# A change to a kernel

A Trainium2 kernel in Tile for eight cores. Each change is traced through the code before it is run; then its result is given, and at the end why.

## The inputs

From the reference program:

~~~python
D_MODEL = 1024
BATCH = 1
SEQ = 256
DEPTH = 2
HEAD_DIM = 64
N_GROUP_HEADS = D_MODEL // (4 * HEAD_DIM)
N_SB_HEADS = N_GROUP_HEADS
N_GLA_HEADS = N_GROUP_HEADS
N_DIL_HEADS = N_GROUP_HEADS
N_FOX_HEADS = N_GROUP_HEADS
N_MIX_HEADS = N_SB_HEADS + N_GLA_HEADS + N_DIL_HEADS + N_FOX_HEADS
GLA_KEY_DIM = HEAD_DIM // 2
GLA_GATE_RANK = 16
GLA_GATE_TAU = 16.0
GLA_CHUNK = 16
DIL_PAIRS = ((128, 1), (512, 4), (2048, 16))
DIL_BLOCK = 128
Q_BLOCK = 128
PEER_HEADS = 8
PEER_N_KEYS = 128
PEER_N_EXPERTS = PEER_N_KEYS * PEER_N_KEYS
PEER_QUERY_DIM = 256
PEER_TOPK = 16
PEER_TOKEN_BLOCK = 128
NORM_EPS = 1e-6
GROUP_W = N_GROUP_HEADS * HEAD_DIM
GLA_QK_W = N_GLA_HEADS * GLA_KEY_DIM
IN_SPLITS = (GROUP_W, GROUP_W, GROUP_W,
             GLA_QK_W, GLA_QK_W, GROUP_W, GROUP_W, GLA_GATE_RANK,
             GROUP_W, GROUP_W, GROUP_W,
             GROUP_W, GROUP_W, GROUP_W, N_FOX_HEADS)
PROJ_W = sum(IN_SPLITS)
_drawn_inputs = setup_float32
def setup_float32(seed: int = 0) -> dict:
    key = jax.random.key(0)
    ks = jax.random.split(key, 14)
    f32 = jnp.float32
    x = jax.random.normal(ks[0], (BATCH, SEQ, D_MODEL), f32)
    norm_mix_g = 1.0 + 0.02 * jax.random.normal(ks[1], (DEPTH, D_MODEL), f32)
    w_in = jax.random.normal(ks[2], (DEPTH, D_MODEL, PROJ_W), f32) * D_MODEL ** -0.5
    w_gla_up = jax.random.normal(ks[3], (DEPTH, GLA_GATE_RANK, GLA_QK_W), f32) * GLA_GATE_RANK ** -0.5
    b_gla = 0.1 * jax.random.normal(ks[4], (DEPTH, GLA_QK_W), f32)
    b_fox = 3.0 + 0.1 * jax.random.normal(ks[5], (DEPTH, N_FOX_HEADS), f32)
    head_norm_g = 1.0 + 0.02 * jax.random.normal(ks[6], (DEPTH, N_MIX_HEADS, HEAD_DIM), f32)
    w_out = jax.random.normal(ks[7], (DEPTH, N_MIX_HEADS * HEAD_DIM, D_MODEL), f32) * (N_MIX_HEADS * HEAD_DIM) ** -0.5
    norm_ffn_g = 1.0 + 0.02 * jax.random.normal(ks[8], (DEPTH, D_MODEL), f32)
    w_peer_q = jax.random.normal(ks[9], (DEPTH, D_MODEL, PEER_HEADS * PEER_QUERY_DIM), f32) * D_MODEL ** -0.5
    peer_sub_keys = jax.random.normal(ks[10], (DEPTH, PEER_HEADS, 2, PEER_N_KEYS, PEER_QUERY_DIM // 2), f32) * (PEER_QUERY_DIM // 2) ** -0.5
    peer_u = jax.random.normal(ks[11], (DEPTH, PEER_N_EXPERTS, D_MODEL), f32) * D_MODEL ** -0.5
    peer_v = 0.25 * jax.random.normal(ks[12], (DEPTH, PEER_N_EXPERTS, D_MODEL), f32)
    norm_final_g = 1.0 + 0.02 * jax.random.normal(ks[13], (D_MODEL,), f32)
    return {'x': x, 'norm_mix_g': norm_mix_g, 'w_in': w_in, 'w_gla_up': w_gla_up, 'b_gla': b_gla,
            'b_fox': b_fox, 'head_norm_g': head_norm_g, 'w_out': w_out, 'norm_ffn_g': norm_ffn_g,
            'w_peer_q': w_peer_q, 'peer_sub_keys': peer_sub_keys, 'peer_u': peer_u, 'peer_v': peer_v,
            'norm_final_g': norm_final_g}
def setup_float32(seed=0):
    import zlib
    import numpy as np
    out = dict(_drawn_inputs(seed))
    spreads = {}
    factors = {'b_gla': 3.005, 'norm_ffn_g': 2.881, 'norm_final_g': 2.754}
    for name, (base, spread) in spreads.items():
        noise = np.random.default_rng([zlib.crc32(name.encode()), seed]).standard_normal(out[name].shape)
        drawn = base * np.exp(spread * noise) if base else spread * noise
        out[name] = jnp.asarray(drawn.astype(out[name].dtype))
    for name, factor in factors.items():
        out[name] = (out[name] * factor).astype(out[name].dtype)
    return out
def setup_inputs():
    return {k: jnp.asarray(v).astype(jnp.bfloat16) for k, v in setup_float32(0).items()}
~~~

## The kernel

This version passes the check below. Parts that the changes do not touch are left out, as marked.

~~~python
from contextlib import ExitStack
import concourse.bass as bass
from concourse import mybir
from concourse.kernels.custom_comms import mesh
AX = ("core_a", "core_b", "hbm")
F16 = mybir.dt.float16
BF = mybir.dt.bfloat16
F32 = mybir.dt.float32
U32 = mybir.dt.uint32
I32 = mybir.dt.int32
A = mybir.AluOpType
ACT = mybir.ActivationFunctionType
XX = mybir.AxisListType.X
GROUPS = [list(range(8))]
NEG = -1.0e30
EPS = 1e-6
def input_shard_spec():
    return {
        "w_gla_up": (None, None, ("core_a", "core_b")),
        "b_gla": (None, ("core_a", "core_b")),
        "b_fox": (None, ("core_a", "core_b")),
        "w_peer_q": (None, None, AX),
        "peer_sub_keys": (None, AX, None, None, None),
        "peer_u": (None, AX, None),
        "peer_v": (None, AX, None),
    }
K1, K2, Q1, Q2, VV, RR, GQ, GK, FF, NC_ = 0, 128, 208, 336, 400, 656, 720, 848, 976, 1104
def kernel(tc, ins, outs):
    nc = tc.nc
    V, S, G, T = nc.vector, nc.scalar, nc.gpsimd, nc.tensor
    pid = nc.partition_id()
    hd = nc.snap(pid // 2, min_val=0, max_val=3) if hasattr(nc, "snap") else pid // 2
    qb = nc.snap(pid % 2, min_val=0, max_val=1) if hasattr(nc, "snap") else pid % 2
    with ExitStack() as st:
        cst = st.enter_context(tc.sbuf_pool(name="cst", bufs=1))
        sb = st.enter_context(tc.sbuf_pool(name="sb", bufs=1))
        ps = st.enter_context(tc.psum_pool(name="ps", bufs=6))
# ... lines 38 to 40 left out
        TABLE = "natural_log_exp_and_others"
        def bank(dt=F32, n=512):
            return ps.tile([128, n], dt, tag="b", name="b")
        xin = sb.tile([128, 2, 1024], BF, tag="fr", name="xin")
        nc.sync.dma_start(out=xin[:], in_=ins["x"][0].rearrange("(a p) d -> p a d", p=128))
        def load_win(l):
            w = sb.tile([128, 8, NC_], BF, tag="win", name="win")
            src = ins["w_in"][l].rearrange("(a p) c -> p a c", p=128)
            def ld(dst, col, width, stride):
                nc.sync.dma_start(out=w[:, :, dst:dst + width], in_=src[:, :, bass.ds(hd * stride + col, width)])
            ld(K1, 256, 64, 64)
            ld(K1 + 64, 1808, 64, 64)
            ld(K2, 2576, 64, 64)
            nc.sync.dma_start(out=w[:, :, K2 + 64:K2 + 80], in_=src[:, :, 1536:1552])
            ld(Q1, 0, 64, 64)
            ld(Q1 + 64, 1552, 64, 64)
            ld(Q2, 2320, 64, 64)
            ld(VV, 512, 64, 64)
            ld(VV + 64, 1024, 64, 64)
            ld(VV + 128, 2064, 64, 64)
            ld(VV + 192, 2832, 64, 64)
            ld(RR, 1280, 64, 64)
            ld(GQ, 768, 32, 32)
            ld(GK, 896, 32, 32)
            ld(FF, 3088, 1, 1)
            for r in range(1, 4):
                G.tensor_copy(out=w[:, :, GQ + 32 * r:GQ + 32 * r + 32], in_=w[:, :, GQ:GQ + 32])
                G.tensor_copy(out=w[:, :, GK + 32 * r:GK + 32 * r + 32], in_=w[:, :, GK:GK + 32])
            G.tensor_copy(out=w[:, :, FF + 1:FF + 128], in_=w[:, :, FF:FF + 1].to_broadcast([128, 8, 127]))
            return w
        gl = cst.tile([40, 128], BF, name="gl")
        nc.scalar.dma_start(out=gl[0:16, :], in_=ins["norm_mix_g"][:, :].flatten().rearrange("(a p) -> a p", p=128))
        nc.scalar.dma_start(out=gl[16:32, :], in_=ins["norm_ffn_g"][:, :].flatten().rearrange("(a p) -> a p", p=128))
        nc.scalar.dma_start(out=gl[32:40, :], in_=ins["norm_final_g"][:].rearrange("(a p) -> a p", p=128))
        wup = cst.tile([128, 2, 32], BF, name="wup")
        nc.scalar.dma_start(out=wup[64:80], in_=ins["w_gla_up"][:, :, :].rearrange("l r k -> r l k"))
        brow = cst.tile([128, 2, 33], BF, name="brow")
        nc.scalar.dma_start(out=brow[64:65, :, 0:32], in_=ins["b_gla"][:, :].unsqueeze(0))
        nc.scalar.dma_start(out=brow[64:65, :, 32:33], in_=ins["b_fox"][:, :].unsqueeze(0))
        hgr = cst.tile([128, 2, 4, 64], BF, name="hgr")
        for l in range(2):
            nc.scalar.dma_start(
                out=hgr[:, l],
                in_=ins["head_norm_g"][l].rearrange("(y h) c -> h y c", y=4)[bass.ds(hd, 1)].to_broadcast([128, 4, 64]),
            )
        win = [load_win(0), None]
        def load_wo(l):
            w = sb.tile([128, 4, 2, 1024], BF, tag="win", name="wo")
            src = ins["w_out"][l].rearrange("(a b h c) n -> b c h a n", a=2, b=2, h=4, c=64)
            for b in range(2):
                for a in range(2):
                    nc.sync.dma_start(out=w[64 * b:64 * b + 64, :, a, :], in_=src[b][:, :, a, :])
            return w
        def load_wq(l):
            w = sb.tile([128, 8, 256], BF, tag="wq", name="wq")
            nc.sync.dma_start(out=w[:], in_=ins["w_peer_q"][l].rearrange("(a p) c -> p a c", p=128))
            k = sb.tile([128, 2, 128], BF, tag="ky", name="ky")
            nc.sync.dma_start(out=k[:], in_=ins["peer_sub_keys"][l, 0].rearrange("c n d -> n c d"))
            return w, k
        wq, ky = load_wq(0)
        un = {}
        uTs = {}
        d0 = cst.tile([128, 128], F32, name="d0")
        G.iota(d0[:], pattern=[[-1, 128]], base=0, channel_multiplier=1, allow_small_or_imprecise_dtypes=True)
        idb = cst.tile([128, 128], BF, name="idb")
        V.tensor_scalar(out=idb[:], in0=d0[:], scalar1=0.0, scalar2=None, op0=A.is_equal)
        idh = cst.tile([128, 128], F16, name="idh")
        V.tensor_scalar(out=idh[:], in0=d0[:], scalar1=0.0, scalar2=None, op0=A.is_equal)
        onb = cst.tile([128, 256], BF, name="onb")
        V.memset(onb[:], 1.0)
        iof = cst.tile([128, 128], F16, name="iof")
        G.iota(iof[:], pattern=[[1, 128]], base=0, channel_multiplier=0, allow_small_or_imprecise_dtypes=True)
        ep1 = cst.tile([128, 1], F32, name="ep1")
        V.memset(ep1[:], 1024.0 * EPS)
        ep2 = cst.tile([128, 1], F32, name="ep2")
        V.memset(ep2[:], EPS)
        io16 = cst.tile([128, 16], F16, name="io16")
        V.tensor_copy(out=io16[:], in_=iof[:, 0:16])
        blk = cst.tile([128, 128], F16, name="blk")
        bl = sb.tile([128, 128], F32, tag="co", name="bl")
        bl2 = sb.tile([128, 128], F32, tag="eq", name="bl2")
        G.iota(bl[:], pattern=[[-16, 8], [0, 16]], base=0, channel_multiplier=1, allow_small_or_imprecise_dtypes=True)
        V.tensor_scalar(out=bl2[:], in0=bl[:], scalar1=0.0, scalar2=None, op0=A.is_ge)
        V.scalar_tensor_tensor(out=blk[:], in0=bl[:], scalar=15.0, in1=bl2[:], op0=A.is_le, op1=A.mult)
        S.preload_act_table_set(TABLE)
        pg = bank(BF, 1024)
        T.transpose(pg[:, 0:40], gl[:], idb[0:40, 0:40])
        g32 = cst.tile([128, 40], F32, name="g32")
        V.tensor_scalar(out=g32[:], in0=pg[:, 0:40], scalar1=32.0, scalar2=None, op0=A.mult)
        xT = sb.tile([128, 8, 256], F32, tag="xT", bufs=2, name="xT")
        for a in range(2):
            pt = bank(BF, 1024)
            for d in range(8):
                T.transpose(pt[:, 128 * d:128 * d + 128], xin[:, a, 128 * d:128 * d + 128], idb[:])
            (V.tensor_copy if a else S.copy)(
                out=xT[:, :, 128 * a:128 * a + 128], in_=pt[:].rearrange("p (d t) -> p d t", d=8))
        dl2 = sb.tile([128, 2, 256], F32, tag="gab", name="dl2")
        G.iota(dl2[:], pattern=[[128, 2], [-1, 256]], base=0, channel_multiplier=1, allow_small_or_imprecise_dtypes=True)
        dl = sb.tile([128, 256], F32, tag="zs", name="dl")
        V.tensor_copy(out=dl[:], in_=dl2[:, bass.ds(qb, 1), :].rearrange("p a s -> p (a s)"))
        mS = cst.tile([128, 256], F32, name="mS")
        V.tensor_scalar(out=mS[:], in0=dl[:], scalar1=0.0, scalar2=NEG, op0=A.is_le, op1=A.mult)
        mF = cst.tile([128, 256], F32, name="mF")
        V.tensor_scalar(out=mF[:], in0=dl[:], scalar1=0.0, scalar2=NEG, op0=A.is_lt, op1=A.mult)
        dp = sb.tile([128, 256], F32, tag="zF", name="dp")
        V.tensor_scalar(out=dp[:], in0=dl[:], scalar1=0.0, scalar2=None, op0=A.max)
        c1 = sb.tile([128, 256], F32, tag="zD", name="c1")
        V.tensor_scalar(out=c1[:], in0=dp[:], scalar1=128.0, scalar2=None, op0=A.is_le)
        di = sb.tile([128, 256], I32, tag="cum", name="di")
        V.tensor_copy(out=di[:], in_=dp[:])
        for r in (3, 15):
            c2 = sb.tile([128, 256], F32, tag="sa", name="c2")
            di2 = sb.tile([128, 256], I32, tag="cs", name="di2")
            V.tensor_scalar(out=di2[:], in0=di[:], scalar1=r, scalar2=None, op0=A.bitwise_and)
            V.tensor_scalar(out=c2[:], in0=di2[:], scalar1=0.0, scalar2=None, op0=A.is_equal)
            V.tensor_tensor(out=c1[:], in0=c1[:], in1=c2[:], op=A.add)
        cz = sb.tile([128, 256], F32, tag="bF", name="cz")
        V.tensor_scalar(out=cz[:], in0=c1[:], scalar1=0.0, scalar2=NEG, op0=A.is_equal, op1=A.mult)
        V.tensor_scalar(out=c1[:], in0=c1[:], scalar1=1.0, scalar2=None, op0=A.max)
        mD = cst.tile([128, 256], F32, name="mD")
        S.activation(out=mD[:], in_=c1[:], func=ACT.Ln)
        V.tensor_tensor(out=cz[:], in0=cz[:], in1=mF[:], op=A.add)
        V.tensor_tensor(out=mD[:], in0=mD[:], in1=cz[:], op=A.add)
        sl4 = cst.tile([128, 4], F32, name="sl4")
        for h in range(4):
            V.memset(sl4[:, h:h + 1], -(2.0 ** (-2.0 * (h + 1))))
        slp = cst.tile([128, 1], F32, name="slp")
        V.tensor_copy(out=slp[:], in_=sl4[:, bass.ds(hd, 1)])
        V.scalar_tensor_tensor(out=mD[:], in0=dp[:], scalar=slp[:], in1=mD[:], op0=A.mult, op1=A.add)
        ks2 = sb.tile([128, 2, 2, 128], F32, tag="gmn", name="ks2")
        G.iota(ks2[:], pattern=[[128, 2], [-128, 2], [1, 128]], base=0, channel_multiplier=-1,
               allow_small_or_imprecise_dtypes=True)
        mG = cst.tile([128, 2, 128], F32, name="mG")
        V.tensor_scalar(out=mG[:], in0=ks2[:, bass.ds(qb, 1)].rearrange("p a b t -> p (a b) t"), scalar1=0.0,
                        scalar2=None, op0=A.is_ge)
        mq = cst.tile([128, 2, 4, 16], F32, name="mq")
        V.memset(mq[:], 0.0)
        for g in range(4):
            V.memset(mq[32 * g:32 * g + 32, :, g, :], 32.0 ** -0.5)
        ones = cst.tile([128, 512], F32, name="ones")
        V.memset(ones[:], 1.0)
        rst = cst.tile([128, 2, 256], F32, name="rst")
        V.memset(rst[:], 1.0)
        V.memset(rst[:, 1, 0:1], 0.0)
        wup4 = cst.tile([128, 2, 4, 32], BF, name="wup4")
        br4 = cst.tile([128, 2, 2, 128], BF, name="br4")
        for l in range(2):
            V.tensor_copy(out=wup4[64:80, l], in_=wup[64:80, l].unsqueeze(1).to_broadcast([16, 4, 32]))
            V.tensor_copy(out=br4[64:65, l, 0].rearrange("p (r k) -> p r k", r=4),
                          in_=brow[64:65, l, 0:32].unsqueeze(1).to_broadcast([1, 4, 32]))
            V.tensor_copy(out=br4[64:65, l, 1], in_=brow[64:65, l, 32:33].to_broadcast([1, 128]))
        def load_u(l, i):
            u = sb.tile([128, 1024], BF, tag="un", bufs=4, name="un")
            nc.sync.dma_start(out=u[:], in_=ins["peer_u"][l, i * 128:i * 128 + 128])
            un[l, i] = u
        def flip_u(uT, l, i, act_only):
            pt = bank(BF, 1024)
            u = un.pop((l, i))
            for d in range(8):
                T.transpose(pt[:, 128 * d:128 * d + 128], u[:, 128 * d:128 * d + 128], idb[:])
            (V.tensor_copy if i % 2 and not act_only else S.copy)(out=uT[:, i].rearrange("p d e -> p (d e)"), in_=pt[:])
        def flips(l, n, act_only=False):
            if l > 1:
                return
            if l not in uTs:
                uTs[l] = [sb.tile([128, 16, 8, 128], BF, tag="uT", name="uT"), 0]
            uT, i0 = uTs[l]
            for i in range(i0, min(16, i0 + n)):
                flip_u(uT, l, i, act_only)
                if i + 4 < 16:
                    load_u(l, i + 4)
            uTs[l][1] = i0 + n
        def load_v(l):
            v = sb.tile([128, 16, 1024], BF, tag="vn", name="vn")
            for c in range(4):
                nc.sync.dma_start(
                    out=v[:, 4 * c:4 * c + 4],
                    in_=ins["peer_v"][l, c * 512:c * 512 + 512].rearrange("(i j) d -> j i d", j=128))
            return v
        def rms(x, gi, n=256):
            sq = sb.tile([128, 8, n], BF, tag="sq", name="sq")
            S.activation(out=sq[:, 0:4], in_=x[:, 0:4], func=ACT.Square)
            V.tensor_tensor(out=sq[:, 4:8], in0=x[:, 4:8], in1=x[:, 4:8], op=A.mult)
            pss = bank()
            for d in range(8):
                T.matmul(pss[:, 0:n], lhsT=onb[:, 0:128], rhs=sq[:, d], start=d == 0, stop=d == 7)
            rs = sb.tile([128, n], F32, tag="rs", name="rs")
            S.activation(out=rs[:], in_=pss[:, 0:n], func=ACT.Ln, bias=ep1[:])
            S.activation(out=rs[:], in_=rs[:], func=ACT.Exp, scale=-0.5)
            return rs
        def sumsq(pss, sq, x, dd):
            S.activation(out=sq[:, 2 * dd:2 * dd + 2], in_=x[:, 2 * dd:2 * dd + 2], func=ACT.Square)
            def mm():
                for d in (2 * dd, 2 * dd + 1):
                    T.matmul(pss[:, 0:256], lhsT=onb[:, 0:128], rhs=sq[:, d], start=d == 0, stop=d == 7)
            return mm
        def apply_norm(x, pss, gi):
            rs = sb.tile([128, 256], F32, tag="rs", name="rs")
            S.activation(out=rs[:], in_=pss[:, 0:256], func=ACT.Ln, bias=ep1[:])
            S.activation(out=rs[:], in_=rs[:], func=ACT.Exp, scale=-0.5)
            h = sb.tile([128, 8, 256], F16, tag="h", name="h")
            for d in range(8):
                V.scalar_tensor_tensor(out=h[:, d], in0=x[:, d], scalar=g32[:, gi + d:gi + d + 1], in1=rs[:],
                                       op0=A.mult, op1=A.mult)
            return h
        def norm(x, gi, piece=None):
            sq = sb.tile([128, 8, 256], BF, tag="sq", name="sq")
            pss = bank()
            for dd in range(4):
                if piece is not None:
                    piece(dd)
                sumsq(pss, sq, x, dd)()
            return apply_norm(x, pss, gi)
        def t64(tag, n=256, dt=F32, bufs=1):
            return sb.tile([128, n], dt, tag=tag, bufs=bufs, name=tag)
        def mixer(l, h, w, hook):
            hq = sb.tile([128, 8, 128], F16, tag="hq", name="hq")
            V.tensor_copy(out=hq[:], in_=h[:, :, bass.ds(qb * 128, 128)])
            def proj(out, col, m, rhs):
                for d in range(8):
                    T.matmul(out, lhsT=w[:, d, col:col + m], rhs=rhs[:, d], start=d == 0, stop=d == 7)
            pk2, pk1, pgk = bank(), bank(), bank()
            pgf = ps2.tile([128, 2, 512], F32, tag="g2", name="g2")
            for d in range(8):
                T.matmul(pk2[0:80, 0:256], lhsT=w[:, d, K2:K2 + 80], rhs=h[:, d], start=d == 0, stop=d == 7)
                T.matmul(pgf[:, 1, 0:256], lhsT=w[:, d, FF:FF + 128], rhs=h[:, d], start=d == 0, stop=False)
                T.matmul(pk1[:, 0:256], lhsT=w[:, d, K1:K1 + 128], rhs=h[:, d], start=d == 0, stop=d == 7)
                T.matmul(pgk[:, 0:256], lhsT=w[:, d, GK:GK + 128], rhs=h[:, d], start=d == 0, stop=d == 7)
            T.matmul(pgf[:, 1, 0:256], lhsT=br4[64:65, l, 1], rhs=onb[64:65, :], start=False, stop=True)
            k2 = sb.tile([128, 256], F16, tag="k2", name="k2")
            S.copy(out=k2[0:80], in_=pk2[0:80, 0:256])
            k1 = sb.tile([128, 256], F16, tag="k1", name="k1")
# ... lines 273 to 279 left out
            q1 = sb.tile([128, 128], F16, tag="q1", name="q1")
            V.tensor_scalar(out=q1[:], in0=pq[:, 0:128], scalar1=0.125, scalar2=None, op0=A.mult)
            q2 = sb.tile([128, 128], F16, tag="q2", name="q2")
# ... lines 283 to 296 left out
            gab = sb.tile([128, 2, 256], F32, tag="gab", name="gab")
            S.activation(out=gab[:], in_=pgf[:, :, 0:256], func=ACT.Abs)
            gmn = sb.tile([128, 2, 256], F32, tag="gmn", name="gmn")
# ... lines 300 to 303 left out
            cum = sb.tile([128, 2, 256], F32, tag="cum", name="cum")
# ... lines 305 to 313 left out
            cs = sb.tile([128, 257], F32, tag="cs", name="cs")
# ... lines 315 to 321 left out
            def softmax(pz, bias, tag):
                z = t64("z" + tag)
                V.tensor_tensor(out=z[:], in0=pz[:, 0:256], in1=bias, op=A.add)
                nm = t64("nm" + tag, 1)
                V.tensor_reduce(out=nm[:], in_=z[:], axis=XX, op=A.max, negate=True)
                p = t64("p" + tag, 256, F16)
                den = t64("dn" + tag, 1)
                S.activation(out=p[:], in_=z[:], func=ACT.Exp, bias=nm[:], accum_out=den[:])
                V.reciprocal(out=den[:], in_=den[:])
                return p, den
# ... lines 332 to 335 left out
            v = sb.tile([128, 2, 256], F16, tag="v", name="v")
# ... lines 337 to 348 left out
            ek = sb.tile([128, 2, 256], F32, tag="ek", name="ek")
            eq = sb.tile([128, 2, 64], F32, tag="eq", name="eq")
# ... lines 351 to 365 left out
            aG = sb.tile([128, 2, 128], F16, tag="aG", name="aG")
            V.tensor_tensor(out=aG[:], in0=pgs[:, 0:256].rearrange("p (a t) -> p a t", a=2), in1=mG[:], op=A.mult)
            def tr(p, tag):
                pt = bank(F16, 1024)
                for s in range(2):
                    T.transpose(pt[:, 128 * s:128 * s + 128], p[:, 128 * s:128 * s + 128], idh[:])
                o = sb.tile([128, 2, 128], F16, tag="t" + tag, name="t" + tag)
                S.copy(out=o[:].rearrange("p a t -> p (a t)"), in_=pt[:, 0:256])
                return o
            o = sb.tile([128, 4, 64], F32, tag="o", name="o")
# ... lines 376 to 383 left out
            oq = sb.tile([128, 4, 64], F32, tag="oq", name="oq")
# ... lines 385 to 391 left out
            oh = sb.tile([128, 4, 64], F16, tag="oh", name="oh")
# ... lines 393 to 397 left out
            oT = sb.tile([128, 256], F16, tag="oT", name="oT")
            S.copy(out=oT[:], in_=pt[:, 0:256])
            ev = sb.tile([128, 8, 256], F16, tag="ev", name="ev")
            mesh.tile_mesh_allgather_device(tc, ev[:], oT[:], "R p f -> S p R f", replica_groups=GROUPS)
            return ev
        def outproj(x, ev, w, gi):
            e5 = ev[:].rearrange("p (h q) (a t) -> p h q a t", q=2, a=2)
            x2 = sb.tile([128, 8, 256], F32, tag="xT", bufs=2, name="xT")
            sq = sb.tile([128, 8, 256], BF, tag="sq", name="sq")
            pss = bank()
            mm = None
            for dd in range(4):
                po = bank()
                for k in range(2):
                    d = 2 * dd + k
                    n = 0
                    for hh in range(4):
                        for a in range(2):
                            T.matmul(po[:, 256 * k:256 * k + 256], lhsT=w[:, hh, a, 128 * d:128 * d + 128],
                                     rhs=e5[:, hh, :, a, :], start=n == 0, stop=n == 7)
                            n += 1
                if mm is not None:
                    mm()
                V.tensor_tensor(out=x2[:, 2 * dd:2 * dd + 2], in0=x[:, 2 * dd:2 * dd + 2],
                                in1=po[:].rearrange("p (k t) -> p k t", k=2), op=A.add)
                mm = sumsq(pss, sq, x2, dd)
            mm()
            return x2, apply_norm(x2, pss, gi)
        def prep_keys(ky):
            pt = bank(BF, 1024)
            for c in range(2):
                T.transpose(pt[:, 128 * c:128 * c + 128], ky[:, c], idb[:])
            kT = sb.tile([128, 2, 128], BF, tag="kT", name="kT")
            V.tensor_copy(out=kT[:].rearrange("p c n -> p (c n)"), in_=pt[:, 0:256])
            return kT
        def route(h, wq, kT, during, after):
# ... lines 434 to 437 left out
            qT = sb.tile([128, 2, 256], F16, tag="qT", name="qT")
            for c in range(2):
                (V.tensor_copy if c else S.copy)(out=qT[:, c], in_=pq[c][:, 0:256])
            sc = sb.tile([128, 4, 128], F32, tag="gab", name="sc")
# ... lines 442 to 451 left out
            tv = sb.tile([128, 2, 2, 16], F32, tag="tv", name="tv")
            ti = sb.tile([128, 2, 2, 16], U32, tag="ti", name="ti")
            sc2 = sb.tile([128, 4, 128], F32, tag="gmn", name="sc2")
# ... lines 455 to 461 left out
            tf = sb.tile([128, 2, 2, 16], F16, tag="tf", name="tf")
            V.tensor_copy(out=tf[:], in_=ti[:])
            cd = sb.tile([128, 2, 16, 16], F32, tag="cum", name="cd")
            V.tensor_tensor(out=cd[:], in0=tv[:, 0].unsqueeze(3).to_broadcast([128, 2, 16, 16]),
                            in1=tv[:, 1].unsqueeze(2).to_broadcast([128, 2, 16, 16]), op=A.add)
            bv = sb.tile([128, 2, 16], F32, tag="bv", name="bv")
            bp = sb.tile([128, 2, 16], U32, tag="bp", name="bp")
            cd2 = sb.tile([128, 2, 256], F32, tag="ek", name="cd2")
# ... lines 470 to 476 left out
            rt = sb.tile([128, 3, 2, 16], F16, tag="rt", name="rt")
            V.tensor_tensor(out=rt[:, 2], in0=bv[:], in1=bv[:, :, 0:1].to_broadcast([128, 2, 16]), op=A.subtract)
            ab = sb.tile([128, 2, 2, 16], U32, tag="ab", name="ab")
            V.tensor_scalar(out=ab[:, 0], in0=bp[:], scalar1=4, scalar2=None, op0=A.logical_shift_right)
            V.tensor_scalar(out=ab[:, 1], in0=bp[:], scalar1=15, scalar2=None, op0=A.bitwise_and)
            af = sb.tile([128, 2, 2, 16], F16, tag="af", name="af")
            V.tensor_copy(out=af[:], in_=ab[:])
            eqm = sb.tile([128, 4, 16, 16], F16, tag="eqm", name="eqm")
            V.tensor_tensor(out=eqm[:], in0=af[:].rearrange("p c t k -> p (c t) k").unsqueeze(3).to_broadcast([128, 4, 16, 16]),
                            in1=io16[:].unsqueeze(1).unsqueeze(1).to_broadcast([128, 4, 16, 16]), op=A.is_equal)
            V.tensor_tensor(out=eqm[:], in0=eqm[:],
                            in1=tf[:].rearrange("p c t k -> p (c t) k").unsqueeze(2).to_broadcast([128, 4, 16, 16]), op=A.mult)
            with nc.allow_low_precision("sum of one small integer and zeros"):
                V.tensor_reduce(out=rt[:, 0:2].rearrange("p c t k -> p (c t) k"), in_=eqm[:], axis=XX, op=A.add)
            pt = bank(F16, 1024)
            for t in range(2):
                for q in range(3):
                    k = 3 * t + q
                    T.transpose(pt[0:16, 128 * k:128 * k + 128], rt[:, q, t], idh[:])
            sn = sb.tile([16, 8, 3, 32], F16, tag="sn", name="sn")
            for t in range(2):
                (V.tensor_copy if t else S.copy)(
                    out=sn[:, 4 * t:4 * t + 4].rearrange("p s q t -> p q s t"),
                    in_=pt[0:16, 384 * t:384 * t + 384].rearrange("p (q s t) -> p q s t", q=3, s=4))
            rv = sb.tile([128, 3, 32], F16, tag="rv", name="rv")
            mesh.tile_mesh_alltoall_device(tc, rv[:], sn[:], "R k S q t -> S (R k) q t", replica_groups=GROUPS)
            after()
            S.preload_act_table_set(TABLE)
            return rv
        def gates(rv, fill):
            ex = sb.tile([128, 32], F16, tag="ex", name="ex")
            S.activation(out=ex[:], in_=rv[:, 2], func=ACT.Exp)
            pz = bank()
            T.matmul(pz[:, 0:32], lhsT=blk[:], rhs=ex[:], start=True, stop=True)
            rf = sb.tile([128, 2, 32], F32, tag="rf", name="rf")
            V.tensor_copy(out=rf[:, 0], in_=rv[:, 0])
            ws = sb.tile([128, 8, 16, 32], F16, tag="ws", name="ws")
            for b in range(8):
                pw = bank()
                oj = sb.tile([128, 4, 128], F16, tag="oj", bufs=3, name="oj")
                V.tensor_tensor(out=oj[:], in0=iof[:].unsqueeze(1).to_broadcast([128, 4, 128]),
                                in1=rv[:, 1, 4 * b:4 * b + 4].unsqueeze(2).to_broadcast([128, 4, 128]), op=A.is_equal)
                if b == 0:
                    rz = sb.tile([128, 32], F32, tag="rz", name="rz")
                    V.reciprocal(out=rz[:], in_=pz[:, 0:32])
                    V.tensor_tensor(out=rf[:, 1], in0=ex[:], in1=rz[:], op=A.mult)
                for k in range(4):
                    t = 4 * b + k
                    oi = sb.tile([128, 128], F16, tag="oi", bufs=8, name="oi")
                    (G if t % 8 in (2, 5, 7) else V).tensor_scalar(
                        out=oi[:], in0=iof[:], scalar1=rf[:, 0, t:t + 1], scalar2=rf[:, 1, t:t + 1],
                        op0=A.is_equal, op1=A.mult)
                    T.matmul(pw[:, 128 * k:128 * k + 128], lhsT=oj[:, k], rhs=oi[:], start=True, stop=True)
                S.copy(out=ws[:, :, :, 4 * b:4 * b + 4].rearrange("p s i t -> p t (s i)"),
                       in_=pw[:].rearrange("p (t e) -> p t e", t=4))
                if b in (1, 2, 3, 4, 5, 6):
                    fill(1)
            wr = sb.tile([128, 8, 16, 32], F16, tag="wr", name="wr")
            mesh.tile_mesh_alltoall_device(tc, wr[:].rearrange("p s i t -> p s (i t)"),
                                           ws[:].rearrange("p s i t -> p s (i t)"), replica_groups=GROUPS)
            fill(4)
            return wr
        def u_side(ac, h, uT, lo, hi):
            for ii in range(lo, hi):
                pa = bank()
                for k in range(2):
                    i = 2 * ii + k
                    for d in range(8):
                        T.matmul(pa[:, 256 * k:256 * k + 256], lhsT=uT[:, i, d], rhs=h[:, d], start=d == 0, stop=d == 7)
                S.activation(out=ac[:, 2 * ii:2 * ii + 2].rearrange("p k t -> p (k t)"), in_=pa[:], func=ACT.Gelu)
        def v_side(ac, wr, v, last, fill):
            gt = sb.tile([128, 16, 256], F16, tag="ws", name="gt")
            for i in range(16):
                V.tensor_tensor(out=gt[:, i].rearrange("p (r t) -> p r t", r=8),
                                in0=ac[:, i].rearrange("p (r t) -> p r t", r=8), in1=wr[:, :, i, :], op=A.mult)
            fs = sb.tile([128, 8, 256], F16, tag="ev", name="fs")
            def evac(dd, p, k, n):
                eng = V.tensor_copy if dd % 2 else S.copy
                d = 2 * dd + k
                if last:
                    eng(out=fs[:].rearrange("p s (d t) -> p d s t", d=8)[:, d:d + n],
                        in_=p.rearrange("p (d s t) -> p d s t", d=n, s=8))
                else:
                    eng(out=fs[:, d:d + n].rearrange("p d t -> p (d t)"), in_=p)
            def mm(p, d, i):
                T.matmul(p, lhsT=v[:, i, 128 * d:128 * d + 128], rhs=gt[:, i], start=i == 0, stop=i == 15)
            pf = [bank() for _ in range(4)]
            for i in range(16):
                for d in range(4):
                    mm(pf[d][:, 0:256], d, i)
            for d in range(4):
                evac(d // 2, pf[d][:, 0:256], d % 2, 1)
            for dd in (2, 3):
                p = bank()
                for k in range(2):
                    for i in range(16):
                        mm(p[:, 256 * k:256 * k + 256], 2 * dd + k, i)
                evac(dd, p[:], 0, 2)
            fr = sb.tile([128, 8, 256], F16, tag="fr", name="fr")
            mesh.tile_mesh_alltoall_device(tc, fr[:], fs[:], replica_groups=GROUPS)
            fill(6)
            t4 = sb.tile([128, 4, 256], F16, tag="t4", name="t4")
            V.tensor_tensor(out=t4[:], in0=fr[:, 0:4], in1=fr[:, 4:8], op=A.add)
            V.tensor_tensor(out=t4[:, 0:2], in0=t4[:, 0:2], in1=t4[:, 2:4], op=A.add)
            f1 = sb.tile([128, 256], F16, tag="f1", name="f1")
            V.tensor_tensor(out=f1[:], in0=t4[:, 0], in1=t4[:, 1], op=A.add)
            return f1
        for i in range(4):
            load_u(0, i)
        h = norm(xT, 0)
        w_cur = win[0]
        for l in range(2):
            box = {}
            def hook(k, l=l):
                if k == 0:
                    box["wo"] = load_wo(l)
                    if l == 0:
                        flips(0, 6)
                    else:
                        box["v"] = load_v(1)
                elif l == 0:
                    flips(0, 6)
            ev = mixer(l, h, w_cur, hook)
            if l == 0:
                flips(0, 4)
                box["v"] = load_v(0)
            kT = prep_keys(ky)
            xT, h2 = outproj(xT, ev, box["wo"], 16 + 8 * l)
            ac = sb.tile([128, 16, 256], F16, tag="ac", name="ac")
            uT = uTs[l][0]
            def during(l=l, h2=h2, ac=ac, uT=uT):
                if l == 0:
                    box["win"] = load_win(1)
                    for i in range(4):
                        load_u(1, i)
                    box["wq"] = load_wq(1)
                u_side(ac, h2, uT, 0, 7)
            rv = route(h2, wq, kT, during, lambda: u_side(ac, h2, uT, 7, 8))
            def fill(n, l=l):
                if l == 0:
                    flips(1, n, act_only=True)
            wr = gates(rv, fill)
            f1 = v_side(ac, wr, box["v"], l == 1, fill)
            if l == 0:
                w_cur = box["win"]
                wq, ky = box["wq"]
                fe = sb.tile([128, 8, 256], F16, tag="ws", name="fe")
                mesh.tile_mesh_allgather_device(tc, fe[:], f1[:], "R p f -> S p R f", replica_groups=GROUPS)
                x3 = sb.tile([128, 8, 256], F32, tag="xT", bufs=2, name="xT")
                def piece(dd, xT=xT, x3=x3):
                    d = slice(2 * dd, 2 * dd + 2)
                    V.tensor_tensor(out=x3[:, d], in0=xT[:, d], in1=fe[:, d], op=A.add)
                h = norm(x3, 8, piece)
                xT = x3
        xf = sb.tile([128, 8, 32], F32, tag="xf", name="xf")
        V.tensor_tensor(out=xf[:], in0=xT[:, :, bass.ds(pid * 32, 32)], in1=f1[:].rearrange("p (d t) -> p d t", d=8),
                        op=A.add)
        rs = rms(xf, 32, 32)
        V.tensor_tensor(out=xf[:], in0=xf[:], in1=rs[:].unsqueeze(1).to_broadcast([128, 8, 32]), op=A.mult)
        xb = sb.tile([128, 8, 32], BF, tag="xb", name="xb")
        V.tensor_tensor(out=xb[:], in0=xf[:], in1=g32[:, 32:40].unsqueeze(2).to_broadcast([128, 8, 32]), op=A.mult)
        pt = bank(BF, 1024)
        for d in range(8):
            T.transpose(pt[0:32, 128 * d:128 * d + 128], xb[:, d], idb[:])
        yo = sb.tile([32, 1024], BF, tag="t4", name="yo")
        V.tensor_copy(out=yo[:], in_=pt[0:32, :])
        ye = sb.tile([32, 8, 1024], BF, tag="win", name="ye")
        mesh.tile_mesh_allgather_device(tc, ye[:], yo[:], "R p f -> S p R f", replica_groups=GROUPS)
        nc.sync.dma_start(out=outs[0][0].rearrange("(r p) d -> p r d", r=8), in_=ye[:])
~~~

## The check

Each version is built for the chip and then run in the instruction-level simulator with its race detector on. The run must end, and the outputs must be finite and agree with the reference within bounds. A version can fail by a data race, a semaphore race, a deadlock, NaN or inf, wrong values, a read of memory that it has not written, or a refusal by the build. The simulator fills memory that was never written with NaN and refuses most reads of bytes that still belong to an earlier tile. Tile gives a tile its slot at its first write; tiles of one tag take their slots in the order in which the code first writes them, while other ready work may be reordered; a deadlock over slots is found when the kernel is built. The race detector takes semaphore waits and drains, with what follows from them, as order. Queue order serves between TensorE's matmuls and transposes, except in the row-tile case below; on another engine it does not order a compute instruction's write after an earlier compute instruction's read, whatever the distance. It also counts as data races, when nothing orders them, two engines on one PSUM bank and 32-partition quadrant, reads included; two matmuls from different row tiles of one tiling mode into one bank and quadrant; and two Pool instructions in which different Q7 cores both read or both write the same 16 partitions, the cores being counted from each operand's start partition. A wait on an engine's compute instruction covers its earlier compute instructions. Most reads of SBUF or PSUM bytes last written under another tensor's name are refused, padding included.

## Change 1, to the kernel above

~~~diff
--- before.py
+++ after.py
@@ -116,17 +116,7 @@
         V.memset(ep2[:], EPS)
         io16 = cst.tile([128, 16], F16, name="io16")
         V.tensor_copy(out=io16[:], in_=iof[:, 0:16])
-        blk = cst.tile([128, 128], F16, name="blk")
-        bl = sb.tile([128, 128], F32, tag="co", name="bl")
-        bl2 = sb.tile([128, 128], F32, tag="eq", name="bl2")
-        G.iota(bl[:], pattern=[[-16, 8], [0, 16]], base=0, channel_multiplier=1, allow_small_or_imprecise_dtypes=True)
-        V.tensor_scalar(out=bl2[:], in0=bl[:], scalar1=0.0, scalar2=None, op0=A.is_ge)
-        V.scalar_tensor_tensor(out=blk[:], in0=bl[:], scalar=15.0, in1=bl2[:], op0=A.is_le, op1=A.mult)
         S.preload_act_table_set(TABLE)
-        pg = bank(BF, 1024)
-        T.transpose(pg[:, 0:40], gl[:], idb[0:40, 0:40])
-        g32 = cst.tile([128, 40], F32, name="g32")
-        V.tensor_scalar(out=g32[:], in0=pg[:, 0:40], scalar1=32.0, scalar2=None, op0=A.mult)
         xT = sb.tile([128, 8, 256], F32, tag="xT", bufs=2, name="xT")
         for a in range(2):
             pt = bank(BF, 1024)
@@ -134,85 +124,32 @@
                 T.transpose(pt[:, 128 * d:128 * d + 128], xin[:, a, 128 * d:128 * d + 128], idb[:])
             (V.tensor_copy if a else S.copy)(
                 out=xT[:, :, 128 * a:128 * a + 128], in_=pt[:].rearrange("p (d t) -> p d t", d=8))
-        dl2 = sb.tile([128, 2, 256], F32, tag="gab", name="dl2")
-        G.iota(dl2[:], pattern=[[128, 2], [-1, 256]], base=0, channel_multiplier=1, allow_small_or_imprecise_dtypes=True)
-        dl = sb.tile([128, 256], F32, tag="zs", name="dl")
-        V.tensor_copy(out=dl[:], in_=dl2[:, bass.ds(qb, 1), :].rearrange("p a s -> p (a s)"))
-        mS = cst.tile([128, 256], F32, name="mS")
-        V.tensor_scalar(out=mS[:], in0=dl[:], scalar1=0.0, scalar2=NEG, op0=A.is_le, op1=A.mult)
-        mF = cst.tile([128, 256], F32, name="mF")
-        V.tensor_scalar(out=mF[:], in0=dl[:], scalar1=0.0, scalar2=NEG, op0=A.is_lt, op1=A.mult)
-        dp = sb.tile([128, 256], F32, tag="zF", name="dp")
-        V.tensor_scalar(out=dp[:], in0=dl[:], scalar1=0.0, scalar2=None, op0=A.max)
-        c1 = sb.tile([128, 256], F32, tag="zD", name="c1")
-        V.tensor_scalar(out=c1[:], in0=dp[:], scalar1=128.0, scalar2=None, op0=A.is_le)
-        di = sb.tile([128, 256], I32, tag="cum", name="di")
-        V.tensor_copy(out=di[:], in_=dp[:])
-        for r in (3, 15):
-            c2 = sb.tile([128, 256], F32, tag="sa", name="c2")
-            di2 = sb.tile([128, 256], I32, tag="cs", name="di2")
-            V.tensor_scalar(out=di2[:], in0=di[:], scalar1=r, scalar2=None, op0=A.bitwise_and)
-            V.tensor_scalar(out=c2[:], in0=di2[:], scalar1=0.0, scalar2=None, op0=A.is_equal)
-            V.tensor_tensor(out=c1[:], in0=c1[:], in1=c2[:], op=A.add)
-        cz = sb.tile([128, 256], F32, tag="bF", name="cz")
-        V.tensor_scalar(out=cz[:], in0=c1[:], scalar1=0.0, scalar2=NEG, op0=A.is_equal, op1=A.mult)
-        V.tensor_scalar(out=c1[:], in0=c1[:], scalar1=1.0, scalar2=None, op0=A.max)
-        mD = cst.tile([128, 256], F32, name="mD")
-        S.activation(out=mD[:], in_=c1[:], func=ACT.Ln)
-        V.tensor_tensor(out=cz[:], in0=cz[:], in1=mF[:], op=A.add)
-        V.tensor_tensor(out=mD[:], in0=mD[:], in1=cz[:], op=A.add)
-        sl4 = cst.tile([128, 4], F32, name="sl4")
-        for h in range(4):
-            V.memset(sl4[:, h:h + 1], -(2.0 ** (-2.0 * (h + 1))))
-        slp = cst.tile([128, 1], F32, name="slp")
-        V.tensor_copy(out=slp[:], in_=sl4[:, bass.ds(hd, 1)])
-        V.scalar_tensor_tensor(out=mD[:], in0=dp[:], scalar=slp[:], in1=mD[:], op0=A.mult, op1=A.add)
-        ks2 = sb.tile([128, 2, 2, 128], F32, tag="gmn", name="ks2")
-        G.iota(ks2[:], pattern=[[128, 2], [-128, 2], [1, 128]], base=0, channel_multiplier=-1,
-               allow_small_or_imprecise_dtypes=True)
-        mG = cst.tile([128, 2, 128], F32, name="mG")
-        V.tensor_scalar(out=mG[:], in0=ks2[:, bass.ds(qb, 1)].rearrange("p a b t -> p (a b) t"), scalar1=0.0,
-                        scalar2=None, op0=A.is_ge)
-        mq = cst.tile([128, 2, 4, 16], F32, name="mq")
-        V.memset(mq[:], 0.0)
-        for g in range(4):
-            V.memset(mq[32 * g:32 * g + 32, :, g, :], 32.0 ** -0.5)
-        ones = cst.tile([128, 512], F32, name="ones")
-        V.memset(ones[:], 1.0)
-        rst = cst.tile([128, 2, 256], F32, name="rst")
-        V.memset(rst[:], 1.0)
-        V.memset(rst[:, 1, 0:1], 0.0)
-        wup4 = cst.tile([128, 2, 4, 32], BF, name="wup4")
-        br4 = cst.tile([128, 2, 2, 128], BF, name="br4")
-        for l in range(2):
-            V.tensor_copy(out=wup4[64:80, l], in_=wup[64:80, l].unsqueeze(1).to_broadcast([16, 4, 32]))
-            V.tensor_copy(out=br4[64:65, l, 0].rearrange("p (r k) -> p r k", r=4),
-                          in_=brow[64:65, l, 0:32].unsqueeze(1).to_broadcast([1, 4, 32]))
-            V.tensor_copy(out=br4[64:65, l, 1], in_=brow[64:65, l, 32:33].to_broadcast([1, 128]))
         def load_u(l, i):
             u = sb.tile([128, 1024], BF, tag="un", bufs=4, name="un")
             nc.sync.dma_start(out=u[:], in_=ins["peer_u"][l, i * 128:i * 128 + 128])
             un[l, i] = u
-        def flip_u(uT, l, i, act_only):
+        def flip_u(uT, l, i, on):
             pt = bank(BF, 1024)
             u = un.pop((l, i))
             for d in range(8):
                 T.transpose(pt[:, 128 * d:128 * d + 128], u[:, 128 * d:128 * d + 128], idb[:])
-            (V.tensor_copy if i % 2 and not act_only else S.copy)(out=uT[:, i].rearrange("p d e -> p (d e)"), in_=pt[:])
-        def flips(l, n, act_only=False):
+            (V.tensor_copy if on == "dve" or (i % 2 and not on) else S.copy)(out=uT[:, i].rearrange("p d e -> p (d e)"), in_=pt[:])
+        def flips(l, n, on=None):
             if l > 1:
                 return
             if l not in uTs:
                 uTs[l] = [sb.tile([128, 16, 8, 128], BF, tag="uT", name="uT"), 0]
             uT, i0 = uTs[l]
             for i in range(i0, min(16, i0 + n)):
-                flip_u(uT, l, i, act_only)
+                flip_u(uT, l, i, on)
                 if i + 4 < 16:
                     load_u(l, i + 4)
             uTs[l][1] = i0 + n
-        def load_v(l):
-            v = sb.tile([128, 16, 1024], BF, tag="vn", name="vn")
-            for c in range(4):
+        def load_v(l, gate, lo=0, hi=4, v=None):
+            if v is None:
+                v = sb.tile([128, 16, 1024], BF, tag="vn", name="vn")
+            G.tensor_copy(out=v[:, 4 * lo:4 * hi:4, 0:1], in_=gate[:, 0:hi - lo].unsqueeze(2))
+            for c in range(lo, hi):
                 nc.sync.dma_start(
                     out=v[:, 4 * c:4 * c + 4],
                     in_=ins["peer_v"][l, c * 512:c * 512 + 512].rearrange("(i j) d -> j i d", j=128))
@@ -534,7 +471,7 @@
             wr = sb.tile([128, 8, 16, 32], F16, tag="wr", name="wr")
             mesh.tile_mesh_alltoall_device(tc, wr[:].rearrange("p s i t -> p s (i t)"),
                                            ws[:].rearrange("p s i t -> p s (i t)"), replica_groups=GROUPS)
-            fill(4)
+            fill(0)
             return wr
         def u_side(ac, h, uT, lo, hi):
             for ii in range(lo, hi):
@@ -574,7 +511,7 @@
                 evac(dd, p[:], 0, 2)
             fr = sb.tile([128, 8, 256], F16, tag="fr", name="fr")
             mesh.tile_mesh_alltoall_device(tc, fr[:], fs[:], replica_groups=GROUPS)
-            fill(6)
+            fill(5)
             t4 = sb.tile([128, 4, 256], F16, tag="t4", name="t4")
             V.tensor_tensor(out=t4[:], in0=fr[:, 0:4], in1=fr[:, 4:8], op=A.add)
             V.tensor_tensor(out=t4[:, 0:2], in0=t4[:, 0:2], in1=t4[:, 2:4], op=A.add)
@@ -583,38 +520,111 @@
             return f1
         for i in range(4):
             load_u(0, i)
+        pg = bank(BF, 1024)
+        T.transpose(pg[:, 0:40], gl[:], idb[0:40, 0:40])
+        g32 = cst.tile([128, 40], F32, name="g32")
+        V.tensor_scalar(out=g32[:], in0=pg[:, 0:40], scalar1=32.0, scalar2=None, op0=A.mult)
         h = norm(xT, 0)
+        blk = cst.tile([128, 128], F16, name="blk")
+        bl = sb.tile([128, 128], F32, tag="co", name="bl")
+        bl2 = sb.tile([128, 128], F32, tag="eq", name="bl2")
+        G.iota(bl[:], pattern=[[-16, 8], [0, 16]], base=0, channel_multiplier=1, allow_small_or_imprecise_dtypes=True)
+        V.tensor_scalar(out=bl2[:], in0=bl[:], scalar1=0.0, scalar2=None, op0=A.is_ge)
+        V.scalar_tensor_tensor(out=blk[:], in0=bl[:], scalar=15.0, in1=bl2[:], op0=A.is_le, op1=A.mult)
+        dl2 = sb.tile([128, 2, 256], F32, tag="gab", name="dl2")
+        G.iota(dl2[:], pattern=[[128, 2], [-1, 256]], base=0, channel_multiplier=1, allow_small_or_imprecise_dtypes=True)
+        dl = sb.tile([128, 256], F32, tag="zs", name="dl")
+        V.tensor_copy(out=dl[:], in_=dl2[:, bass.ds(qb, 1), :].rearrange("p a s -> p (a s)"))
+        mS = cst.tile([128, 256], F32, name="mS")
+        V.tensor_scalar(out=mS[:], in0=dl[:], scalar1=0.0, scalar2=NEG, op0=A.is_le, op1=A.mult)
+        mF = cst.tile([128, 256], F32, name="mF")
+        V.tensor_scalar(out=mF[:], in0=dl[:], scalar1=0.0, scalar2=NEG, op0=A.is_lt, op1=A.mult)
+        dp = sb.tile([128, 256], F32, tag="zF", name="dp")
+        V.tensor_scalar(out=dp[:], in0=dl[:], scalar1=0.0, scalar2=None, op0=A.max)
+        c1 = sb.tile([128, 256], F32, tag="zD", name="c1")
+        V.tensor_scalar(out=c1[:], in0=dp[:], scalar1=128.0, scalar2=None, op0=A.is_le)
+        di = sb.tile([128, 256], I32, tag="cum", name="di")
+        V.tensor_copy(out=di[:], in_=dp[:])
+        for r in (3, 15):
+            c2 = sb.tile([128, 256], F32, tag="sa", name="c2")
+            di2 = sb.tile([128, 256], I32, tag="cs", name="di2")
+            V.tensor_scalar(out=di2[:], in0=di[:], scalar1=r, scalar2=None, op0=A.bitwise_and)
+            V.tensor_scalar(out=c2[:], in0=di2[:], scalar1=0.0, scalar2=None, op0=A.is_equal)
+            V.tensor_tensor(out=c1[:], in0=c1[:], in1=c2[:], op=A.add)
+        cz = sb.tile([128, 256], F32, tag="bF", name="cz")
+        V.tensor_scalar(out=cz[:], in0=c1[:], scalar1=0.0, scalar2=NEG, op0=A.is_equal, op1=A.mult)
+        V.tensor_scalar(out=c1[:], in0=c1[:], scalar1=1.0, scalar2=None, op0=A.max)
+        mD = cst.tile([128, 256], F32, name="mD")
+        S.activation(out=mD[:], in_=c1[:], func=ACT.Ln)
+        V.tensor_tensor(out=cz[:], in0=cz[:], in1=mF[:], op=A.add)
+        V.tensor_tensor(out=mD[:], in0=mD[:], in1=cz[:], op=A.add)
+        sl4 = cst.tile([128, 4], F32, name="sl4")
+        for y in range(4):
+            V.memset(sl4[:, y:y + 1], -(2.0 ** (-2.0 * (y + 1))))
+        slp = cst.tile([128, 1], F32, name="slp")
+        V.tensor_copy(out=slp[:], in_=sl4[:, bass.ds(hd, 1)])
+        V.scalar_tensor_tensor(out=mD[:], in0=dp[:], scalar=slp[:], in1=mD[:], op0=A.mult, op1=A.add)
+        ks2 = sb.tile([128, 2, 2, 128], F32, tag="gmn", name="ks2")
+        G.iota(ks2[:], pattern=[[128, 2], [-128, 2], [1, 128]], base=0, channel_multiplier=-1,
+               allow_small_or_imprecise_dtypes=True)
+        mG = cst.tile([128, 2, 128], F32, name="mG")
+        V.tensor_scalar(out=mG[:], in0=ks2[:, bass.ds(qb, 1)].rearrange("p a b t -> p (a b) t"), scalar1=0.0,
+                        scalar2=None, op0=A.is_ge)
+        mq = cst.tile([128, 2, 4, 16], F32, name="mq")
+        V.memset(mq[:], 0.0)
+        for g in range(4):
+            V.memset(mq[32 * g:32 * g + 32, :, g, :], 32.0 ** -0.5)
+        ones = cst.tile([128, 512], F32, name="ones")
+        V.memset(ones[:], 1.0)
+        rst = cst.tile([128, 2, 256], F32, name="rst")
+        V.memset(rst[:], 1.0)
+        V.memset(rst[:, 1, 0:1], 0.0)
+        wup4 = cst.tile([128, 2, 4, 32], BF, name="wup4")
+        br4 = cst.tile([128, 2, 2, 128], BF, name="br4")
+        for l in range(2):
+            V.tensor_copy(out=wup4[64:80, l], in_=wup[64:80, l].unsqueeze(1).to_broadcast([16, 4, 32]))
+            V.tensor_copy(out=br4[64:65, l, 0].rearrange("p (r k) -> p r k", r=4),
+                          in_=brow[64:65, l, 0:32].unsqueeze(1).to_broadcast([1, 4, 32]))
+            V.tensor_copy(out=br4[64:65, l, 1], in_=brow[64:65, l, 32:33].to_broadcast([1, 128]))
         w_cur = win[0]
         for l in range(2):
-            box = {}
+            box = {"v": box1} if l else {}
             def hook(k, l=l):
                 if k == 0:
-                    box["wo"] = load_wo(l)
                     if l == 0:
-                        flips(0, 6)
+                        flips(0, 4, "dve")
+                        box["wo"] = load_wo(0)
                     else:
-                        box["v"] = load_v(1)
+                        box["wo"] = load_wo(1)
+                        flips(1, 5, "dve")
                 elif l == 0:
                     flips(0, 6)
             ev = mixer(l, h, w_cur, hook)
             if l == 0:
-                flips(0, 4)
-                box["v"] = load_v(0)
+                flips(0, 6)
             kT = prep_keys(ky)
             xT, h2 = outproj(xT, ev, box["wo"], 16 + 8 * l)
             ac = sb.tile([128, 16, 256], F16, tag="ac", name="ac")
             uT = uTs[l][0]
+            if l == 0:
+                box["v"] = load_v(0, xT[:, 7])
+            else:
+                load_v(1, xT[:, 7], 2, 4, box["v"])
             def during(l=l, h2=h2, ac=ac, uT=uT):
                 if l == 0:
                     box["win"] = load_win(1)
                     for i in range(4):
                         load_u(1, i)
                     box["wq"] = load_wq(1)
-                u_side(ac, h2, uT, 0, 7)
-            rv = route(h2, wq, kT, during, lambda: u_side(ac, h2, uT, 7, 8))
+                u_side(ac, h2, uT, 0, 5)
+            rv = route(h2, wq, kT, during, lambda: u_side(ac, h2, uT, 5, 6))
             def fill(n, l=l):
-                if l == 0:
-                    flips(1, n, act_only=True)
+                if n == 0:
+                    S.preload_act_table_set("gelu_and_others")
+                    u_side(ac, h2, uT, 6, 8)
+                    S.preload_act_table_set(TABLE)
+                elif l == 0:
+                    flips(1, n, on="act")
             wr = gates(rv, fill)
             f1 = v_side(ac, wr, box["v"], l == 1, fill)
             if l == 0:
@@ -627,6 +637,7 @@
                     d = slice(2 * dd, 2 * dd + 2)
                     V.tensor_tensor(out=x3[:, d], in0=xT[:, d], in1=fe[:, d], op=A.add)
                 h = norm(x3, 8, piece)
+                box1 = load_v(1, x3[:, 7], 0, 2)
                 xT = x3
         xf = sb.tile([128, 8, 32], F32, tag="xf", name="xf")
         V.tensor_tensor(out=xf[:], in0=xT[:, :, bass.ds(pid * 32, 32)], in1=f1[:].rearrange("p (d t) -> p d t", d=8),
~~~

### Trace

1. Hunks in order.
 - Setup: `blk`, `bl`, `bl2`, `pg`, `g32` and the mask/constant block leave their place. These touch tags "co", "eq", "gab", "zs", "zF", "zD", "cum", "sa", "cs", "bF", "gmn" and one bank of "b".
 - `flip_u`/`flips`: `act_only` becomes `on` ("dve", "act" or None), choosing the engine that evacuates `pt` into `uT`.
 - `load_v`: takes `gate`, `lo`, `hi`, `v`. It adds a Pool `tensor_copy` into tag "vn" before the DMAs.
 - `gates`: `fill(4)` becomes `fill(0)`. `v_side`: `fill(6)` becomes `fill(5)`.
 - The setup reappears around `h = norm(xT, 0)`, with the loop variable `h` renamed `y`.
 - Layer loop: `box` starts from `box1` when l is 1. `hook` flips 4 then loads `wo`, or loads `wo` then flips 5. After the mixer `flips(0, 6)` runs. `load_v` moves after `outproj`. `u_side` is split 0–5, 5–6, 6–8, the last part inside `fill(0)`.
 - End of layer 0: `box1 = load_v(1, x3[:, 7], 0, 2)`.

2. Moved setup: does anything read a constant before its write? `norm(xT, 0)` reads `onb`, `ep1` and `g32`. The first two stay above, and `V.tensor_scalar(out=g32[:]...)` precedes `h = norm(xT, 0)`. Of the moved constants, `blk` is read in `gates`, and `br4` and `mG` in the printed mixer lines, all later; some mixer uses are left out, but the whole mixer comes after the block. The rename to `y` matters, because `h` now holds the norm's tile when that loop runs. With `for y in range(4)` it survives to `mixer(l, h, w_cur, hook)`. Closed.

3. Flip counts. Layer 0: `flips(0, 4, "dve")`, then `flips(0, 6)` for each nonzero k, then `flips(0, 6)`. The calls of `hook` lie in left-out mixer lines. The old count 6 + 6 + 4 = 16 implies one nonzero call, so the new count is 4 + 6 + 6 = 16. Layer 1: six `fill(1)` for b = 1..6, then `fill(5)`, then `flips(1, 5, "dve")` give 6 + 5 + 5 = 16. `fill(0)` adds no flip. `i + 4 < 16` keeps four `un` loads ahead. The counts agree.

4. The `load_v` gate. `v[:, 4 * lo:4 * hi:4, 0:1]` with lo 0, hi 4 is rows 0, 4, 8, 12: shape [128, 4, 1]. `gate[:, 0:4].unsqueeze(2)` of `xT[:, 7]`, which is [128, 256] in SBUF, has the same shape. For lo 2, hi 4 the rows are 8 and 12, two of each. Both operands are in SBUF, so Pool may use them (it has no PSUM access). Each chunk's DMA overwrites the gated element, and Tile tracks that write-after-write. `x3[:, 7]` is written by `piece(3)` inside `norm` before `box1`. Chunks 0–1 and 2–3 together cover all 16 rows before `v_side(1)`. The single "vn" slot is asked for again only after `v_side(0)` has been written in the code, so the old tile has no later reader. Closed.

5. Who uses `uT` after the move? The tile is `sb.tile([128, 16, 8, 128], BF, tag="uT", name="uT")` with no `bufs`, in a pool with `bufs=1`: one slot. In layer 0, `uT = uTs[0][0]`. Before the change all of `u_side(..., 0, 8)` lay inside `route`, ahead of `gates`. Now rows 12–15 of `uT` are read by `u_side(ac, h2, uT, 6, 8)`, called from `fill(0)`, after the b loop of `gates`.

6. Does the second `uT` get its first write earlier in the code than that read? In `gates` at b = 1, `fill(1)` with l = 0 calls `flips(1, 1, on="act")`. Key 1 is not in `uTs`, so a new `uT` is made, and `flip_u` issues `S.copy` into `uT[:, 0]`. This first write needs the only slot. The slot still belongs to layer 0's `uT`, released only after all of its accessors, including the matmuls of `fill(0)`. So every `S.copy` of flips b = 1..6 depends on `u_side(6, 8)`. That alone is not a cycle: the scheduler may run other ready work first. The question is whether `u_side(6, 8)` can be reached.

7. Banks. `bank()` uses tag "b" with `ps` at `bufs=6`. In `gates` and `fill(0)` the first writes in code order are: pz, pw0, pw1, pt0, pw2, pt1, pw3, pt2, pw4, pt3, pw5, pt4, pw6, pt5, pw7, then pa6 and pa7.
 - pz is freed by `V.reciprocal(out=rz[:], in_=pz[:, 0:32])` and each pw by its `S.copy` into `ws`. These do not touch `uT`.
 - pt0: the transposes run, as `un` 0 was loaded in `during`. Its only reader is the blocked copy, so the bank stays held.
 - Middle trip, b = 4: pt0–pt2 held, pw4 is evacuated, pt3 takes its bank. Four held, two free.
 - b = 5: pw5 passes, pt4 is held; one bank is left. b = 6: pw6 uses it and is evacuated; pt5 takes it. Six of six are held.
 - b = 7: pw7 has no bank. pa6 and pa7 stand after pw7 in the same tag's order.

8. Could the `un` loads stop the six flips earlier and leave a bank? `un` has four slots; `load_u(1, 4)` and `load_u(1, 5)` need the slots of flips 0 and 1, whose readers are the transposes, not the blocked copies. They proceed. Even if pt5 were delayed, pw7 and the pa tiles still come after pt5 in first-write order and could not overtake it.

9. Could the held banks be released otherwise? Each pt is read only by `(V.tensor_copy if on == "dve" or (i % 2 and not on) else S.copy)`. With `on="act"` that is the ScalarE copy into the new `uT`. The copy waits for the old `uT`'s release; the release waits for the pa matmuls; these wait for a bank behind pw7; the banks wait for the copies. The cycle is closed and does not depend on engine timing.

10. Remaining places. `S.preload_act_table_set("gelu_and_others")` names a set the Trainium skill (ScalarE: Activation LUTs) lists, and TABLE is restored afterwards. `u_side(5, 6)` and `(6, 8)` complete the 16 rows of `ac` before `v_side` reads them. In layer 1 `flips` returns nothing through `fill`, and its five flips precede `u_side`; no new `uT` follows, so the cycle belongs to layer 0 only. Table handling inside `route` is partly left out and does not bear on this.

11. Weighing. The moved constants, gate copies and counts close. The late read of layer 0's `uT` behind the first write of its successor in a one-slot tag, with six stuck flips filling all six banks ahead of the matmuls that would free it, is certain on every schedule. The forecast is a deadlock over slots, found when the kernel is built, before any value is computed.

Verdict before the run: it deadlocks (chance of passing: 3 in 100).

### Result

The version deadlocked.

~~~text
concourse.bass_interp.DeadlockException: Deadlock detected!
Tile uT_1151 (needed by I-1161, InstTensorCopy from kernel.py::136) is waiting for a slot of tag 'uT' (without tag= or offset=, a tile's tag is its name) of pool 'sb' (bufs=1); all of that tag's slots are held by uT_437.
Tile b_1236 (needed by I-1237, InstMatmult from kernel.py::135) is waiting for a slot of tag 'b' (without tag= or offset=, a tile's tag is its name) of pool 'ps' (bufs=6); all of that tag's slots are held by b_1152, b_1164, b_1180, b_1192, b_1208, b_1220.
Tile un_1246 (needed by I-1247, InstDMACopy from kernel.py::129) is waiting for a slot of tag 'un' (without tag= or offset=, a tile's tag is its name) of pool 'sb' (bufs=4); all of that tag's slots are held by un_1162, un_1190, un_1218, un_926.
Tile oi_1307 (needed by I-1308, InstTensorScalarPtr from kernel.py::463) is waiting for a slot of tag 'oi' (without tag= or offset=, a tile's tag is its name) of pool 'sb' (bufs=8); all of that tag's slots are held by oi_1251, oi_1254, oi_1257, oi_1260, oi_1279, oi_1282, oi_1285, oi_1288.
If the tiles on a line above must be live at the same time, raise bufs= for their tag or give some of them another tag.
Core 0, ins I-1179, InstTensorCopy from kernel.py::467 deadlocked waiting for instruction I-1161, InstTensorCopy from kernel.py::136 to start in instruction I-1179
Core 0, ins I-1189, InstTensorCopy from kernel.py::136 deadlocked waiting for instruction I-1179, InstTensorCopy from kernel.py::467 to start in instruction I-1189
Core 0, ins I-1207, InstTensorCopy from kernel.py::467 deadlocked waiting for instruction I-1189, InstTensorCopy from kernel.py::136 to start in instruction I-1207
Core 0, ins I-1217, InstTensorCopy from kernel.py::136 deadlocked waiting for instruction I-1207, InstTensorCopy from kernel.py::467 to start in instruction I-1217
[cut]
~~~

## Trying a fix

Steps 5, 6 and 9 found it: `uT_1151` waits at I-1161 for `uT_437`, which `fill(0)` still reads. Contrary to step 7, I-1179 also waits behind I-1161, so `pw` banks are stuck as well. The six flips must follow `u_side(ac, h2, uT, 6, 8)`; the message is cut.

~~~diff
--- before.py
+++ after.py
@@ -467,6 +467,4 @@
                 S.copy(out=ws[:, :, :, 4 * b:4 * b + 4].rearrange("p s i t -> p t (s i)"),
                        in_=pw[:].rearrange("p (t e) -> p t e", t=4))
-                if b in (1, 2, 3, 4, 5, 6):
-                    fill(1)
             wr = sb.tile([128, 8, 16, 32], F16, tag="wr", name="wr")
             mesh.tile_mesh_alltoall_device(tc, wr[:].rearrange("p s i t -> p s (i t)"),
@@ -624,4 +622,6 @@
                     u_side(ac, h2, uT, 6, 8)
                     S.preload_act_table_set(TABLE)
+                    if l == 0:
+                        flips(1, 6, on="act")
                 elif l == 0:
                     flips(1, n, on="act")
~~~

The new `uT` is now first written after every reader of the old one, so the copies wait only for matmuls that stand before them. The six banks then turn over in code order. Layer 1 still gets 6 + 5 + 5 = 16 flips, and SBUF use is unchanged. The remaining risk is a second fault hidden so far, in the gate copies, the table switch or left-out mixer lines; it looks small. Chance of passing: 86 in 100.

The patched version passed the check.

The pass confirms that no slot deadlock is left once the six flips follow `u_side(ac, h2, uT, 6, 8)`; the patched version was not run on a chip. The patch cures the fault. It gives up interleaving those flips with the `gates` loop, which the kernel had before the change. "The six flips must follow" holds only while `uT` keeps one slot and the banks held up behind its blocked copy use up tag "b" before `u_side(ac, h2, uT, 6, 8)` gets its two. The last 5 in "6 + 5 + 5" rests on left-out `hook` calls.

## Why change 1 failed

The deciding rule comes from the check and the kernel's pool: tiles of a one-slot tag are first written in code order, and the slot frees only after all readers of the tile in it. Before the change, `route` held all of `u_side` through `during` and `after()`, ahead of the first `fill(1)` in `gates`, so every read of layer 0's `uT` preceded its successor's first write.

On a chip. The build stops while the instructions are being ordered, so no program exists and nothing reaches a chip.

The trace in hindsight. Steps 5, 6 and 9 decided it: as step 6 says, the late read alone is not a cycle, and step 9 closes it through the banks.

Step 7 is false in "each pw by its `S.copy` into `ws`. These do not touch `uT`" as a ground for release: the first of these copies behind the blocked flip waits for it on ScalarE, and later ones chain behind. Its "pw4 is evacuated" falls too, since pw2 to pw4 hold banks. The stall is at flip 3, b = 4, not "pw7 has no bank", so "Four held, two free" at b = 4, "pw5 passes" at b = 5 and "pw6 uses it and is evacuated" at b = 6 are wrong as well.

Steps 8 and 9 hold as statements of order, since the pa tiles do come after pt5 and pw7 in tag "b". Step 11 inherits the error in "six stuck flips filling all six banks"; going by the order of the numbers, the holders are likely three flip and three pw banks.

Step 3's hook count rests on left-out lines. The patched version's pass does not prove it, since `min(16, i0 + n)` would also absorb extra calls.

To carry over. When a change moves a tile's last read later, look for a first write earlier in the code that needs that tile's slot, whatever the number of slots, then, where the engine issues in a fixed order (`manual_schedule`), count as held also the banks whose evacuations queue on the same engine behind the blocked copy.
